# A change to a kernel

A Trainium2 kernel in Tile. Each change is traced through the code before it is run; then its result is given, and at the end why.

## The inputs

From the reference program:

~~~python
D_MODEL = 1024
BATCH = 1
SEQ = 256
DEPTH = 2
GRID_W = 64
CTX_LEN = 256
N_MIXERS = 2
EXPAND = 2
D_INNER = EXPAND * D_MODEL
HG_HEAD_DIM = 128
HG_HEADS = D_INNER // HG_HEAD_DIM
HG_CHUNK = 32
N_HG_LAYERS = (DEPTH + 1) // 2
MLA_NOPE_DIM = 128
MLA_ROPE_DIM = 64
MLA_V_DIM = 128
MLA_HEADS = D_INNER // MLA_V_DIM
MLA_Q_RANK = D_MODEL // 4
MLA_KV_RANK = D_MODEL // 8
MLA_SCALE = (MLA_NOPE_DIM + MLA_ROPE_DIM) ** -0.5
N_MLA_LAYERS = DEPTH // 2
ROPE_THETA = 10000.0
ROPE_AXIS_DIM = MLA_ROPE_DIM // 2
Q_BLOCK = 128
NORM_EPS = 1e-6
N_Q_HEADS = 8
N_KV_HEADS = 2
HEAD_DIM = 64
Q_PER_KV = N_Q_HEADS // N_KV_HEADS
ATTN_WIDTH = N_Q_HEADS * HEAD_DIM
KV_WIDTH = N_KV_HEADS * HEAD_DIM
WINDOW = 128
BLOCK = 128
ROPE_BASE = 10000.0
POOL_GROUPS = 4
POOL_GROUP_DIM = 64
POOL_WIDTH = POOL_GROUPS * POOL_GROUP_DIM
POOL_WINDOWS = (2, 4, 8, 16)
FOURIER_GROUPS = 4
FOURIER_GROUP_DIM = 64
FOURIER_WIDTH = FOURIER_GROUPS * FOURIER_GROUP_DIM
N_BRANCHES = 3
D_FF = 2816
def setup_inputs(seed=0):
    out = dict(first_inputs(seed))
    for name, value in second_inputs(seed + 1).items():
        if name != "x":
            out[name + "_2"] = value
    return out
def setup_inputs(seed=0):
    import zlib
    import numpy as np
    out = dict(_drawn_inputs(seed))
    spreads = {}
    factors = {'mla_qa_norm': 2.774,
     'ctx_2': 4.292,
     'norm_mix_2': 8.0,
     'norm_ffn_2': 8.0,
     'attn_sink_2': 8.0,
     'pool_scale_2': 8.0}
    for name, (base, spread) in spreads.items():
        noise = np.random.default_rng([zlib.crc32(name.encode()), seed]).standard_normal(out[name].shape)
        drawn = base * np.exp(spread * noise) if base else spread * noise
        out[name] = __import__('jax').numpy.asarray(drawn.astype(out[name].dtype))
    for name, factor in factors.items():
        out[name] = (out[name] * factor).astype(out[name].dtype)
    return out
~~~

## The kernel

This version passes the check below. Parts that the changes do not touch are left out, as marked.

~~~python
from contextlib import ExitStack
from types import SimpleNamespace
import numpy as np
import concourse.bass as bass
import concourse.tile as tile
from concourse import mybir
from concourse._compat import with_exitstack
F32 = mybir.dt.float32
F32R = mybir.dt.float32r
I32 = mybir.dt.int32
U8 = mybir.dt.uint8
AF = mybir.ActivationFunctionType
# ... lines 13 to 15 left out
P = 128
DM = 1024
# ... lines 18 to 22 left out
def shape_constants():
# ... lines 24 to 37 left out
    col = (t % 64).astype(f32)
# ... lines 39 to 48 left out
    for g, w in enumerate((2, 4, 8, 16)):
        lo = np.clip(t - w // 2, 0, 256)
        hi = np.clip(t - w // 2 + w, 0, 256)
# ... lines 52 to 68 left out
def tile_two_blocks(ctx: ExitStack, tc: tile.TileContext, I, out: bass.AP):
    nc = tc.nc
    act, dve, pe, pool = nc.scalar, nc.vector, nc.tensor, nc.gpsimd
    tp = lambda name, bufs=1, **kw: tc.tile_pool(name=name, bufs=bufs, **kw)
    ctx.enter_context(tc.manual_schedule())
    const = ctx.enter_context(tp("const"))
# ... lines 75 to 77 left out
    sp = ctx.enter_context(tp("sp", 4))
# ... lines 79 to 81 left out
    RAW, HL = 3, 4
    SRAW, SHL = 7, 6
    LAG, DMA_RATE = 120.0, 360.0
    def bank(kind="mm"):
        p = ps_mm if kind == "mm" else ps_sm
        return p.tile([P, 512], F32, tag="ps" + kind, name="ps" + kind)
    def row4k(name, shape=(P, DM)):
        return sp.tile(list(shape), F32, tag="xn", name=name, bufs=4)
    def row2k(name, shape=(P, 512), dt=F32):
        return sp.tile(list(shape), dt, tag="nh_t", name=name, bufs=3)
    def small(tag, n=16):
        return sp.tile([P, n], F32, tag=tag, name=tag)
# ... lines 94 to 96 left out
    last = [0.0]
# ... lines 98 to 116 left out
        last[0] = max(last[0], end + LAG)
# ... lines 118 to 151 left out
    def dma(dst, src, after=0.0):
# ... lines 153 to 156 left out
        last[0] = max(last[0], busy["dma"] + 2000)
    def mm(o, a, b, start, stop):
        pe.matmul(o, a, b, start=start, stop=stop)
        n = int(np.prod(b.shape[1:]))
        clk[0] = max(clk[0], when(a, b)) + n * (1 if b.dtype == F32R else 4) / 2.4 + 3
        made[id(o.tensor)] = (clk[0] + LAG, o)
# ... lines 163 to 166 left out
    def spawn(gen, delay=0.0):
        chains.append([when(*delay) if isinstance(delay, tuple) else clk[0] + delay, gen, None])
    def tell(key, t=None):
        done[key] = last[0] if t is None else t
    halves = []
    def both(key):
        if key in halves:
            tell(key, 0.0)
        halves.append(key)
    class has:
        def __init__(self, *keys):
            self.keys = keys
        def __call__(self):
            return all(k in done for k in self.keys)
        def due(self):
            return max([done[k] for k in self.keys], default=0.0)
# ... lines 183 to 203 left out
        last[0] = 0.0
# ... lines 205 to 225 left out
        return min(got, key=due) if got else None
# ... lines 227 to 258 left out
    def load_chunk(j, after):
        loaded.append(j)
        raw = place("raw", F32, j, SRAW, RAW)
# ... lines 262 to 268 left out
    def weights_hi():
        for j, (parts, fn, need) in enumerate(plan):
# ... lines 271 to 273 left out
            raw = raws[j]
# ... lines 275 to 277 left out
            else:
                m, n = raw.shape[1], fn or parts[0].shape[1]
                hi = place("hi", F32R, j, SHL, HL)
# ... lines 281 to 283 left out
    def weights_lo():
        for j, (parts, fn, need) in enumerate(plan):
            yield has(("whi", j))
            raw = raws.pop(j)
            if isinstance(fn, tuple):
                parts_of[j] = fn[1](raw, parts_of[j])
            else:
                hi, n = parts_of[j]
                m = hi.shape[1]
                lo = place("lo", F32R, j, SHL, HL)
# ... lines 294 to 297 left out
    class Item:
        def __init__(self, run, chunks=(), need=None, first=None):
            self.run, self.need, self.chunks, self.start = run, need, chunks, first or len(chunks)
# ... lines 301 to 304 left out
    def run_items(items):
        for it in items:
# ... lines 307 to 315 left out
            last[0] = 0.0
            for r in it.run(w):
# ... lines 318 to 322 left out
                last[0] = 0.0
# ... lines 324 to 329 left out
    def mm3(ps, ops, start=True, stop=True, every=0):
# ... lines 331 to 340 left out
    def rsqrt(dst, src, scale, n):
        v, t, z = (small(tag, 4)[:, :n] for tag in ("rs_v", "rs_t", "rs_z"))
        f = (256 / 3) ** 2
        dve.tensor_scalar(v, src, scale * f, EPS * f, ALU.mult, ALU.add)
        dve.tensor_scalar(dst.bitcast(I32), v.bitcast(I32), -0.5, 0x5F3759DF - (1 << 31), ALU.mult, ALU.add)
# ... lines 346 to 352 left out
        dve.scalar_tensor_tensor(z, t, -3.0, dst, ALU.add, ALU.mult)
        times_square(z)
        dve.scalar_tensor_tensor(t, t, -40 / 3, t, ALU.add, ALU.mult)
        dve.scalar_tensor_tensor(dst, t, 80.0, z, ALU.add, ALU.mult)
    def load(name, shape, src, dt=F32, p=const):
# ... lines 358 to 365 left out
    col_rows = [
# ... lines 367 to 370 left out
        [("b_mod", 96, fl(I["b_mod_2"])), ("mix", 16, fl(I["norm_mix_2"])), ("ffn", 16, fl(I["norm_ffn_2"]))],
        [("cw0", 88, cw[0:88]), ("c2", 8, fl(I["c_2"])),
         ("cc2", 8, I["c_ctx_2"].rearrange("(r p) -> r p", p=P)), ("pscale", 4, fl(I["pool_scale_2"]))],
        [("cw1", 88, cw[88:176])], [("cw2", 88, cw[176:264])]]
    col = {}
    def load_cols(idx):
        rows = col_rows[idx]
        n = sum(r[1] for r in rows)
        t = sp.tile([P, P], F32, tag="rows", name="rows", bufs=1)
        o = 0
        for _, k, src in rows:
# ... lines 382 to 384 left out
        ps = bank("sm")
        tr(ps[:, :n], t[:n, :], ident[:n, :n])
        dst = const.tile([P, n], F32, tag=f"cols{idx}", name=f"cols{idx}")
        act.copy(dst, ps[:, :n])
        o = 0
        for name, k, _ in rows:
# ... lines 391 to 400 stand in the diff
            dve.tensor_tensor(st[:, :, 2 * j + 1], sg[:, :8], st[:, :, 2 * j], ALU.subtract)
        cst[cname] = st
    ada_left = []
    def ada(n):
        got = []
        while len(got) < n and ada_left:
            w, cname, bias, b0, mname, j, k = ada_left.pop(0)
# ... lines 408 to 419 stand in the diff
            ps = bank("sm")
            for b in range(4):
                tr(ps[:, 4 * b:4 * b + 4], r[:, b * P:(b + 1) * P], ident[:4, :4])
            t4 = sp.tile([P, 16], F32, tag="ada_t", name="ada_t", bufs=2)
            act.copy(t4, ps[:, :16])
            v = t4.rearrange("p (b v h) -> p b v h", b=4, v=2)
            m = mod[mname][:, 4 * j:4 * j + 4, :]
            dve.tensor_tensor(m, v[:, :, :, 0], v[:, :, :, 1], ALU.add)
            dve.tensor_tensor(m, m, col[bias][:, b0 + 4 * j:b0 + 4 * j + 4].unsqueeze(2).to_broadcast([P, 4, 2]),
                              ALU.add)
            tell((mname, j))
        def run(wk):
            if k2 == 0:
                yield sm_room(1)
                sm_hold(1)
                hold.append(bank("sm"))
            for i in range(2):
                k = 2 * k2 + i
                mm(hold[0][:4, :], cst[cname][:, k, :], wk[i][0], k == 0, False)
                mm(hold[0][:4, :], cst[cname][:, k, :], wk[i][1], False, k == KD - 1)
            if k2 == 3:
                spawn(fin())
            yield 0
        return Item(run, cut(w[k2 * 256:(k2 + 1) * 256, j * 512:(j + 1) * 512]))
    def mods(name, lo, hi):
        return has(*[(name, j) for j in range(lo // 4, (hi + 3) // 4)])
    def gate_rows(g, m, base, vec, name, mul=None):
        t = sp.tile([P, 16], F32, tag="g_c", name="g_c", bufs=2)[:, :8]
        dve.tensor_tensor(t, m[:, base:base + 8, vec], mul, ALU.mult)
        yield
        ps = bank("sm")
        tr(ps[:8, :P], t, ident)
        r = sp.tile([8, P], F32, tag="g_r", name="g_r", bufs=2)
        act.copy(r, ps[:8, :P])
        d = dramp.tile([8, P], F32, tag="d" + name, name="d" + name)
        dma(d, r)
        dma(g, bass.AP(d.tensor, d.offset, [[0, P], [1, DM]]))
        tell("g" + name)
    def mod_cols(gain, m, sc, sh, name):
        A = const.tile([P, 8, 2], F32, tag="A" + name, name="A" + name)
        dve.tensor_scalar(A, m[:, sc:sc + 8, :], 1.0, None, ALU.add)
        dve.tensor_tensor(A, A, gain.unsqueeze(2).to_broadcast([P, 8, 2]), ALU.mult)
        return A, m[:, sh:sh + 8, :]
    sums = {}
    def sq_half(key, i, n, src, hf):
        if key not in sums:
            sums[key] = small("sums", 6)
        yield (src,)
        act.activation(bank("sm"), src[:, hf * 512:hf * 512 + 512], AF.Square,
                       accum_out=sums[key][:, hf * n + i:hf * n + i + 1])
        tell((key, "sq", i, hf))
    def inv_rms(key, n, scale):
        ss, rs = sums.pop(key), small("rs", 2)[:, :n]
        dve.tensor_tensor(ss[:, 4:4 + n], ss[:, 0:n], ss[:, n:2 * n], ALU.add)
        rsqrt(rs, ss[:, 4:4 + n], scale, n)
        return rs
    def norm_rows(src, dst, key, halves=(0, 1)):
        n = len(src)
        for i in range(n):
            for hf in halves:
                spawn(sq_half(key, i, n, src[i], hf))
        yield has(*[(key, "sq", i, hf) for i in range(n) for hf in range(2)])
        rs = inv_rms(key, n, 1.0 / DM)
        for i in range(n):
            if i:
                act.activation(dst[i], src[i], AF.Copy, scale=rs[:, i:i + 1])
            else:
                dve.tensor_scalar(dst[i], src[i], rs[:, i:i + 1], None, ALU.mult)
        yield tuple(dst)
    parts_on = [0]
    def norm_T(xn, AB, vec, h, tks, key, ready=None):
        A, B = AB
# ... lines 492 to 494 left out
        def part(kp):
# ... lines 496 to 499 left out
            ps = bank("sm").rearrange("p (k t) -> p k t", k=m)
# ... lines 501 to 504 left out
            for j in range(m):
                k = m * kp + j
                a, b = A[:, k, vec:vec + 1], B[:, k, vec:vec + 1]
                if kp % 2:
                    dve.tensor_scalar(tm[:, j], ps[:, j], a, b, ALU.mult, ALU.add)
                else:
                    act.activation(tm[:, j], ps[:, j], AF.Identity, bias=b, scale=a)
# ... lines 512 to 516 left out
            tell((key, "T", kp))
            parts_on[0] -= 1
        for kp in range(KD // m):
            spawn(part(kp))
        yield has(*[(key, "T", kp) for kp in range(KD // m)])
        for tk in tks:
            tell((key[0], tk), max(done[key, "T", kp] for kp in range(KD // m)))
    def norm_chain(src, AB, vec, h, tks, name, halves=(0, 1)):
        key = (name, tks)
        xn = [row4k("xn") for _ in tks]
        yield from norm_rows(src, xn, key, halves)
        yield from norm_T(xn, AB(), vec, h, tks, key)
    def gated_half(key, i, n, y, hf, gkey, g):
        yield from sq_half(key, i, n, y, hf)
# ... lines 531 to 534 left out
        tell((key, "g", i, hf))
    def post_norm(y, xi, dst, key, by=1.0):
        n = len(y)
        yield has(*[(key, "g", i, hf) for i in range(n) for hf in range(2)])
        rs = inv_rms(key, n, by * by / DM)
        if by != 1.0:
            dve.tensor_scalar(rs, rs, by, None, ALU.mult)
# ... lines 542 to 554 left out
    st = SimpleNamespace()
# ... lines 556 to 562 left out
    for j in range(6):
        ada_left += [(I["ada_w"][1], "c", "ada_b", 24, "mod1", j, k) for k in range(4)]
    for l in range(2):
        for j in range(12):
            ada_left += [(I["w_mod_2"][l], "c2", "b_mod", 48 * l, f"bmod{l}", j, k) for k in range(4)]
# ... lines 568 to 572 left out
    st.X, st.F, st.q, st.z, st.v, st.y = {}, {}, {}, {}, {}, {}
    def l0_proj(hd, kind, off):
        def run(wk):
            h = hT["a"]
            yield banks(1)
            ps = bank("mm")
            for a, b in (SEGS if hd == 0 and kind in "qf" else ((0, T),)):
                if a == 256:
                    yield has(*pair("h0", 1))
                yield from mm3(ps[:, a:b], [wk[k] + (h[0][:, k, a:b], h[1][:, k, a:b]) for k in range(KD)], every=1)
            fetch(evict(ps), ps)
        def evict(ps):
            if kind == "q":
                qs = st.l0.tile([P, T], F32, tag="qs", name="qs", bufs=2)
# ... lines 587 to 591 left out
            elif kind == "z":
                zs = st.l0.tile([P, T], F32, tag="zs", name="zs", bufs=2)
# ... lines 594 to 598 left out
                tell(("z", hd))
            else:
                d = 0 if kind == "f" else 1
                if d == 0:
                    st.X[hd] = st.l0.tile([P, 4, T], F32, tag="X", name="X", bufs=2)
# ... lines 604 to 608 left out
                act.activation(X[:, ks], ps, AF.Sigmoid, scale=-1.0)
                fetched()
                yield
                dve.tensor_scalar(F[:, d], F[:, d], o, b_, ALU.mult, ALU.add)
                dve.tensor_tensor(X[:, qd], qs, F[:, d], ALU.mult)
                dve.tensor_scalar(X[:, ks], X[:, ks], o, None, ALU.mult)
                if d == 1:
                    spawn(hgrn(hd))
# ... lines 617 to 620 left out
        return Item(run, cut(HW[:, c:c + P]), need)
    def l0_v(hd):
        def run(wk):
            h = hT["a"]
            v = st.l0.tile([P, 4, 256], F32, tag="v", name="v", bufs=2)
            for t2 in range(2):
                yield banks(1)
                ps = bank("mm")
                for i in range(2):
                    t = slice((2 * t2 + i) * P, (2 * t2 + i + 1) * P)
                    yield from mm3(ps[:, i * 256:(i + 1) * 256],
                                   [(h[0][:, k, t], h[1][:, k, t]) + wk[k] for k in range(KD)], every=2)
                    yield 0
                act.copy(v[:, 2 * t2:2 * t2 + 2, :], ps.rearrange("p (i n) -> p i n", i=2))
            for j in range(2):
                st.v[hd + j] = v[:, :, j * P:(j + 1) * P]
                tell(("v", hd + j))
# ... lines 638 to 643 stand in the diff
        def mixed_keys(lv):
            h = 1 << lv
            Km = l0.tile([P, T], F32, tag="Km", name="Km", bufs=2)
            act.copy(Km.rearrange("p (b s i) -> p b s i", s=2, i=h),
                     ap_of(x, 0, [[2 * h, T // (2 * h)], [3 * T + h, 2], [1, h]]))
            return Km
        Km = mixed_keys(0)
        yield (Kd, Km)
        ps = bank("sm")
        for c in range(4):
            mm(ps[:, c * P:(c + 1) * P], Kd[:, c * P:(c + 1) * P], qs[:, c * P:(c + 1) * P], True, True)
        A = l0.tile([P, 4, P], F32, tag="A", name="A", bufs=2)
        dve.tensor_tensor(A, ps.rearrange("p (c t) -> p c t", c=4),
                          ident.unsqueeze(1).to_broadcast([P, 4, P]), ALU.mult)
        Tl = st.F.pop(hd)
        for lv in range(7):
            h = 1 << lv
            nb = T // (2 * h)
            ps = bank("sm")
# ... lines 663 to 667 left out
            dve.tensor_tensor(xs[:, 2:4, :, 1], xs[:, 2:4, :, 1],
                              t[:, :, :, 0].unsqueeze(3).to_broadcast([P, 2, nb, h]), ALU.mult)
            dve.tensor_tensor(xs[:, 0:2, :, 0], xs[:, 0:2, :, 0],
                              t[:, :, :, 1].unsqueeze(3).to_broadcast([P, 2, nb, h]), ALU.mult)
            Tl = l0.tile([P, 2, max(nb, 8)], F32, tag=f"T{lv + 1}", name="Tn", bufs=1)[:, :, :nb]
            dve.tensor_tensor(Tl, t[:, :, :, 0], t[:, :, :, 1], ALU.mult)
            dve.copy_predicated(A.rearrange("p c t -> p (c t)"),
                                st.lvl[:, lv].rearrange("p c t -> p (c t)"), ps)
            if lv < 6:
# ... lines 677 to 682 stand in the diff
        for s in range(2):
            ca, cb = slice(2 * s * P, 2 * s * P + P), slice(2 * s * P + P, 2 * s * P + 2 * P)
            mm(ps[:, (2 * s) * P:(2 * s + 1) * P], x[:, 0, ca], x[:, 2, cb], True, True)
            mm(ps[:, (2 * s + 1) * P:(2 * s + 2) * P], x[:, 3, cb], x[:, 1, ca], True, True)
        ao = l0.tile([P, 4, P], F32, tag="Ao", name="Ao", bufs=1)
        act.copy(ao, ps.rearrange("p (c t) -> p c t", c=4))
# ... lines 689 to 694 left out
        ps = bank("sm")
        for i, (sl, c) in enumerate(((0, 0), (0, 1), (3, 0), (3, 1))):
            tr(ps[:, i * P:(i + 1) * P], x[:, sl, c * P:(c + 1) * P], ident)
        kt = l0.tile([P, 4, P], F32, tag="kt", name="kt", bufs=1)
        act.copy(kt, ps.rearrange("p (c t) -> p c t", c=4))
        yield
        ps = bank("sm")
# ... lines 702 to 704 left out
        S = l0.tile([P, 2, P], F32, tag="S", name="S", bufs=1)
        act.copy(S, ps[:, :256].rearrange("p (d t) -> p d t", d=2))
        yield
        O = bank("sm")
        for c in range(4):
            o = O[:, c * P:(c + 1) * P]
            s, i = divmod(c, 2)
            mm(o, A[:, c, :], v[:, c, :], True, False)
# ... lines 713 to 717 left out
        tell(("O", hd), 0.0)
        ssq, rs = small("hg_ss", 4), small("hg_rs", 4)
# ... lines 720 to 722 left out
        rsqrt(rs[:, :4], ssq[:, :4], 1.0 / P, 4)
        dve.tensor_tensor(on, O.rearrange("p (c t) -> p c t", c=4),
                          rs[:, :4].unsqueeze(2).to_broadcast([P, 4, P]), ALU.mult)
# ... lines 726 to 728 left out
        ps = bank("sm")
        for c in range(4):
            tr(ps[:, c * P:(c + 1) * P], on[:, c], ident)
        dve.scalar_tensor_tensor(zs, ps, col["ogain"], zs, ALU.mult, ALU.mult)
# ... lines 733 to 737 left out
        st.y[hd] = (yh, yl)
        tell(("hg", hd))
    def l0_out(g, hf):
        def run(wk):
            ys = [st.y[4 * g + i] for i in range(4)]
            for tk in range(4):
                yield from l0_rows(ys, tk, hf, wk, g == 0)
            both(("out0", g))
        return Item(run, cut(I["hg_w_out"][0][4 * g * P:(4 * g + 4) * P, hf * 512:hf * 512 + 512]),
                    has(*[("hg", 4 * g + i) for i in range(4)]))
    def l0_rows(ys, tk, hf, wk, first=False):
        yield banks(1)
        ps = bank("mm")
        yield from mm3(ps, rows_ops(ys, tk, wk), every=1)
# ... lines 752 to 754 left out
        else:
            dve.tensor_tensor(o, o, ps, ALU.add)
        yield 0
    def l0_last():
        def run(wk):
            ys = [st.y[12 + i] for i in range(4)]
            quiet[0] = True
            for tk in (2, 3, 0, 1):
                g = group(tk)
                for hf in range(2):
                    if len(wk) == 4 * hf:
                        yield 4
                    yield from l0_rows(ys, tk, hf, wk[4 * hf:4 * hf + 4])
                    spawn(gated_half(("x0", g), tk - g[0], len(g), xr[tk], hf, f"gate0{tk // 2}",
                                     lambda s=tk // 2: st.G0[s]))
                if tk == g[-1]:
                    spawn(post0(g))
            tell(("out0", 3), 0.0)
        w = I["hg_w_out"][0][12 * P:, :]
        return Item(run, cut(w[:, 0:512]) + cut(w[:, 512:1024]), has(*[("hg", 12 + i) for i in range(4)]), 2)
    def post0(g):
        src = [x_in(tk) for tk in g]
        rows = [xr[tk] for tk in g]
        if g[0] == 0:
            yield has(*pair("h1", 1))
        yield from post_norm(rows, src, rows, ("x0", g))
        if g[0] == 2:
            hT["b"] = new_h()
        yield mods("mod1", 0, 16)
        yield from norm_chain(rows, lambda: st.AB1, 1 - g[0] // 2, hT["b"], g, "h1")
    def items_of(order, make):
        got = []
        for name in order.split():
            got += ada(1) if name == "A" else [make[name[0]](int(name[1:] or 0))]
# ... lines 789 to 794 left out
    st.qn, st.qp, st.qa, st.wv, st.zz, st.ym = {}, {}, {}, {}, {}, {}
    def l1_qa():
        def run(wk):
            h = hT["b"]
            st.qa_r = row2k("qa_r", (P, 2, 256))
            for tk in range(2):
                yield has(("h1", tk + 2))
                quiet[0] = False
                l1_rows(h, tk + 2, wk, st.qa_r[:, tk], slice(0, 256))
                yield 0
            spawn(l1_qa_chain())
        return Item(run, cut(MW[:, 0:256]))
    def l1_kv():
        def run(wk):
            h = hT["b"]
            st.kv_r = st.l1.tile([P, 4, 256], F32, tag="qn0", name="kv_r", bufs=1)
            for tk in (2, 3, 0, 1):
                yield has(("h1", tk))
                l1_rows(h, tk, wk, st.kv_r[:, tk, 0:192], slice(64, 256))
                yield 0
            spawn(l1_kv_chain())
        return Item(run, cut(MW[:, 192:448]))
    def l1_rows(h, tk, w, dst, cols):
        t = slice(tk * P, tk * P + P)
        ps = bank("mm")
        mm3_(ps[:, :256], [(h[0][:, k, t], h[1][:, k, t]) + w[k] for k in range(KD)])
        act.copy(dst, ps[:, cols])
# ... lines 822 to 828 stand in the diff
        rsqrt(rs[:, 0:4], ss[:, 0:4], 1.0 / 128, 4)
        dve.tensor_tensor(kv_r[:, :, 0:128], kv_r[:, :, 0:128],
                          rs[:, 0:4].unsqueeze(2).to_broadcast([P, 4, 128]), ALU.mult)
        kp = row2k("kp", (P, 4, 1, 2, 64))
        for tk in range(4):
            src = kv_r[:, tk, 128:192].unsqueeze(1)
            if tk < 2:
# ... lines 836 to 840 left out
        ps = bank("sm")
# ... lines 842 to 844 left out
        dve.tensor_scalar(tm, ps, col["kvan"], None, ALU.mult)
        split(st.kvT[0], st.kvT[1], tm)
        ps = bank("sm")
        for tk in range(4):
            tr(ps[:, tk * P:(tk + 1) * P], kp[:, tk].rearrange("p a b c -> p (a b c)"), ident)
        kh = row2k("kh", dt=F32R)
        act.copy(kh, ps)
        dve.tensor_copy(st.kst[0:64], kh[0:64])
        dve.tensor_tensor(st.kst[64:128], ps[64:128], kh[64:128], ALU.subtract)
        tm = row2k("tm2", (P, 4, 128))
        dve.tensor_tensor(tm, kv_r[:, :, 0:128], st.kvg.unsqueeze(1).to_broadcast([P, 4, 128]), ALU.mult)
        split(st.kvR[0], st.kvR[1], tm)
# ... lines 857 to 863 stand in the diff
        rsqrt(rs[:, 0:2], ss[:, 0:2], 1.0 / 256, 2)
        dve.tensor_tensor(qa_r, qa_r, rs[:, 0:2].unsqueeze(2).to_broadcast([P, 2, 256]), ALU.mult)
        yield
        ps = bank("sm")
        for k in range(2):
            for tk in range(2):
                tr(ps[:, k * 256 + tk * P:k * 256 + (tk + 1) * P], qa_r[:, tk, k * P:(k + 1) * P], ident)
        tm = row2k("tm", (P, 2, 256))
        for k in range(2):
            dve.tensor_scalar(tm[:, k], ps[:, k * 256:(k + 1) * 256], col["qan"][:, k:k + 1], None, ALU.mult)
        split(st.qaT[0], st.qaT[1], tm)
        tell("qa")
    def rope_mla(dst, src, tk, nh):
        c = st.rope1[:, tk, 0].unsqueeze(1).to_broadcast([P, nh, 32])
        s = st.rope1[:, tk, 1].unsqueeze(1).to_broadcast([P, nh, 32])
        t = [st.l1.tile([P, 4, 32], F32, tag=f"rp{i}", name=f"rp{i}", bufs=1)[:, :nh] for i in range(4)]
# ... lines 880 to 884 left out
        for j in range(2):
            dve.tensor_tensor(dst[:, :, j, 0:32], t[0], t[1], ALU.subtract)
            dve.tensor_tensor(dst[:, :, j, 32:64], t[2], t[3], ALU.add)
    def l1_q(g):
        def run(wk):
            l1, qaT = st.l1, st.qaT
            qv = [tuple(a.rearrange("p (h c) -> p h c", c=192) for a in w) for w in wk]
            qr = [row2k("qr", (P, 4, 2, 64)) for _ in range(2)]
            for tk in range(2):
                ps = bank("mm")
                t = slice(tk * P, tk * P + P)
                yield from mm3(ps[:, :256], [(qaT[0][:, k, t], qaT[1][:, k, t],
                                              qv[k][0][:, :, 128:192], qv[k][1][:, :, 128:192]) for k in range(2)])
                rope_mla(qr[tk], ps[:, :256].rearrange("p (h c) -> p h c", c=64), tk, 4)
                yield 0
            qn = [l1.tile([P, 4, 256], F32R, tag=f"qn{i}", name=f"qn{i}", bufs=1) for i in range(2)]
            for i2 in range(2):
                ps = bank("mm")
                for j in range(2):
                    i = 2 * i2 + j
                    yield from mm3(ps[:, j * 256:(j + 1) * 256],
                                   [(qv[k][0][:, i, 0:128], qv[k][1][:, i, 0:128], qaT[0][:, k], qaT[1][:, k])
                                    for k in range(2)])
                    yield 0
                sl = slice(2 * i2, 2 * i2 + 2)
                split(qn[0][:, sl], qn[1][:, sl], ps.rearrange("p (i t) -> p i t", i=2))
            st.qn[g] = qn
            spawn(l1_qp_chain(g, qr), tuple(qr))
        need = [("abs", g - 1)] if g else []
        need += [("at", 4 * (g - 1) - 1)] if g > 1 else []
        return Item(run, cut(I["mla_w_qb"][0][:, g * 768:(g + 1) * 768]), has("kv", "qa", *need))
    def l1_qp_chain(g, qr):
# ... lines 917 to 919 left out
        for tk in range(2):
            ps = bank("sm")
# ... lines 922 to 926 left out
        st.qp[g] = qp
        tell(("qp", g))
    def l1_kvw(g):
        def hi(raw):
            l1 = st.l1
            v = raw.rearrange("p (h s c) -> p h s c", s=2, c=128)
            wk = l1.tile([P, 4, P], F32, tag="wk", name="wk", bufs=1)
            wv = [l1.tile([P, 4, P], F32R, tag=f"wv{i}", name=f"wv{i}", bufs=2) for i in range(2)]
            act.copy(wk, v[:, :, 0])
            act.copy(wv[0], v[:, :, 1])
            return wk, wv
        def lo(raw, w):
            wk, wv = w
            v = raw.rearrange("p (h s c) -> p h s c", s=2, c=128)
            dve.tensor_tensor(wv[1], v[:, :, 1], wv[0], ALU.subtract)
            return [w]
        def run(w):
            (wk, wv), = w
            st.wv[g] = wv
            ps = bank("mm")
            for i in range(4):
                tr(ps[:, i * P:(i + 1) * P], wk[:, i], ident)
            wt = [st.l1.tile([P, 4, P], F32R, tag=f"wt{i}", name=f"wt{i}", bufs=1) for i in range(2)]
            split(wt[0], wt[1], ps.rearrange("p (i t) -> p i t", i=4))
            spawn(l1_abs_chain(g, wt), tuple(wt))
            yield 0
# ... lines 953 to 973 left out
        def run(wk):
            h = hT["b"]
            z = st.l1.tile([P, 2, 256], F32, tag="z", name="z", bufs=3)
            ps = bank("mm")
            for j in range(2):
                m = slice(j * P, j * P + P)
                yield from mm3(ps[:, j * 256:(j + 1) * 256],
                               [(wk[k][0][:, m], wk[k][1][:, m], h[0][:, k, 256:], h[1][:, k, 256:])
                                for k in range(KD)], every=2)
                yield 0
            v = ps.rearrange("p (a b) -> p a b", a=2)
            act.activation(z, v, AF.Tanh, scale=0.5)
            dve.scalar_tensor_tensor(z, z, 1.0, v, ALU.add, ALU.mult)
            for j in range(2):
                st.zz[2 * pr + j] = z[:, j]
                tell(("zz", 2 * pr + j))
        return Item(run, cut(MW[:, 448 + pr * 256:448 + (pr + 1) * 256]),
                    has(("at", 2 * pr - 5)) if pr > 2 else None)
    def l1_head(hd):
# ... lines 993 to 1003 left out
        sc = [bank("sm") for _ in range(2)]
        for tk, ps in enumerate(sc):
# ... lines 1006 to 1012 left out
        for tk, ps in enumerate(sc):
# ... lines 1014 to 1045 left out
        ps = bank("sm")
# ... lines 1047 to 1056 left out
        ps = bank("sm")
# ... lines 1058 to 1068 left out
        st.ym[hd] = (yh, yl)
# ... lines 1070 to 1072 left out
        def run(wk):
            ys = [st.ym[4 * g + i] for i in range(4)]
            for tk in range(2):
                ps = bank("mm")
                yield from mm3(ps, rows_ops(ys, tk, wk), every=1)
                o = xr[tk][:, cols]
                if g == 0:
                    act.copy(o, ps)
                else:
                    dve.tensor_tensor(o, o, ps, ALU.add)
                yield 0
                if g == 3:
                    g_ = group(2 + tk)
                    spawn(gated_half(("x1", g_), 2 + tk - g_[0], len(g_), xr[tk], hf, "gate1", lambda: st.G1))
                    if hf == 1 and 2 + tk == g_[-1]:
                        spawn(post1(g_))
            both(("out1", g))
        return Item(run, cut(I["mla_w_out"][0][4 * g * P:(4 * g + 4) * P, cols]),
                    has(*[("at", 4 * g + i) for i in range(4)]))
    def post1(g):
        rows = [xr[tk] for tk in g]
# ... lines 1094 to 1099 left out
        st.G1 = row4k("G1")
# ... lines 1101 to 1104 left out
        st.ABm[0] = mod_cols(col["mix"][:, 0:8], mod["bmod0"], 8, 0, "m0")
# ... lines 1106 to 1120 left out
    st.ABm, st.ABf = {}, {}
    def b2_items(l):
        last = l == 1
# ... lines 1124 to 1129 left out
        bm = f"bmod{l}"
# ... lines 1131 to 1164 left out
            def run(wk):
                h = hT[hk]
                for tk in (2, 3, 0, 1) if last else tks:
                    yield has((hkey, tk))
                    yield from kv(h, wk[0:KD], tk)
                    if tk in tks:
                        if len(wk) == KD:
                            yield 4
                        yield from q(h, wk[KD:], 0, tk)
                spawn(k_chain())
            return Item(run, cut(W[:, 0:256]) + cut(W[:, 256:512]), None, 2)
        def q1():
            def run(wk):
                for tk in tks:
                    yield from q(hT[hk], wk, 1, tk)
# ... lines 1180 to 1212 left out
            def run(wk):
                ps = bank("mm")
                yield from wT(hk, wk, ps, t0, T)
                if kind == "u":
                    spawn(pool_chain(j, ps))
                else:
                    fT = row2k("fT")[:, :N]
                    act.copy(fT, ps[:, :N])
                    spawn(four_chain(j, fT), (fT,))
                yield 0
# ... lines 1223 to 1268 left out
        def head(hd):
# ... lines 1270 to 1287 left out
            for kind, tk0, nk in kinds:
                p_ = row4k("p2", (P, 2, 512))
                s8 = small("b_st", 8)
                if kind == "lat":
                    sc = [bank("sm"), bank("sm")]
                else:
                    b = bank("sm")
                    sc = [b[:, 0:256], b[:, 256:512]]
# ... lines 1296 to 1299 left out
                if kind == "lat":
                    for i in range(2):
                        b0 = 384 if i == 0 else 256
# ... lines 1303 to 1373 left out
            def run(w):
                s_ = L.sg[b, m] = L.yp[:, m] if b == 1 else row2k("sg")[:, :N]
                yield from gate(s_, w)
                yield 0
            need = has(("kst", l), ("q", l, 0), ("q", l, 1), *branches) if b == 1 and not last else all_h
            return Item(run, gate_chunks(b, m), need)
        def merge_pf(m2):
            def run(w):
                for j in range(2):
                    s_, s2 = L.yp[:, m2 + j], L.sg.pop((2, m2 + j))
                    times(s_, w[j:4:2], L.plT)
                    yield 0
                    times(s2, w[4 + j:8:2], L.foT)
                    dve.tensor_tensor(s_, s_, s2, ALU.add)
                    yield 0
            mc = slice(m2 * P, m2 * P + 2 * P)
            return Item(run, [([I["w_br_pool_2"][l][:, mc], I["w_br_four_2"][l][:, mc]], P, None)], has(*branches))
        def merge_a(m2):
            def run(w):
                for j in range(2):
                    s_ = L.sg.pop((0, m2 + j))
                    times(s_, w[j:8:2], L.oT)
                    dve.tensor_tensor(s_, s_, L.yp[:, m2 + j], ALU.add)
                    spawn(evict(m2 + j, s_), (s_,))
                    yield 0
            def evict(m, s_):
# ... lines 1400 to 1402 left out
                tell(("ym", l, m))
            mc = slice(m2 * P, m2 * P + 2 * P)
            return Item(run, [([I["w_br_attn_2"][l][:, mc]], P, None)], has(*[("o", l, i) for i in range(8)]))
        def rows_res(ys, w, nk, g, key, r0=0, skey=None, after=None, single=False, order=tks):
            items, hold = [], {}
            def one(hf, k0, kc):
                cols = slice(hf * 512, hf * 512 + 512)
                def run(wk):
                    if k0 == 0:
                        yield banks(min(3, nt))
                        if nt > 3:
                            yield sm_room(1)
                            sm_hold(1)
                        hold[hf] = [bank("mm" if i < 3 else "sm") for i in range(nt)]
                    yy = [ys(k0 + k) for k in range(kc)]
                    for tk in order:
                        i = tk - tb
                        tt = slice(tk * P - t0, tk * P - t0 + P)
                        ps = hold[hf][i]
                        for k in range(0, kc, 2):
                            if len(wk) == k:
                                yield k // 2 + 1
                            yield from mm3(ps, [(yy[i][0][:, tt], yy[i][1][:, tt]) + wk[i]
                                                for i in range(k, min(k + 2, kc))],
                                           start=k0 + k == 0, stop=k0 + kc == nk and k + 2 >= kc, every=1)
                            yield 0
                        if k0 + kc == nk:
                            yield has(f"g{g}{1 if tk < 2 else 0}")
                            r = row2k("rt")
                            x = xr[tk][:, cols]
                            dve.tensor_tensor(r, ps, L.G[tk // 2][:, cols], ALU.mult)
                            if i == 3:
                                sm_hold(-1)
                            (dve if hf else pool).tensor_tensor(x, x, r, ALU.add)
                            if after is not None:
                                g_ = group(tk, single)
                                spawn(sq_half((skey, g_), tk - g_[0], len(g_), xr[tk], hf))
                                if hf == 1 and tk == g_[-1]:
                                    after(g_)
                        yield 0
                rows = w[k0 * P:(k0 + kc) * P, cols]
                return Item(run, cut(rows), has(*[(key, l, r0 + k0 + k) for k in range(kc)]), 1)
            for k0 in range(0, nk, 2):
                items.append(one(0, k0, min(2, nk - k0)))
            for k0 in range(0, nk - 8, 2):
                items.append(one(1, k0, min(2, nk - 8 - k0)))
            items.append(one(1, nk - 8, 8))
            return items
        def gates(base, name, by):
            yield mods(bm, base, base + 8)
            L.G = [None if last else row4k("gc"), row4k("gl")]
            for v in range(2):
                if L.G[v] is not None:
                    yield from gate_rows(L.G[v], mod[bm], base, 1 - v, f"{name}{1 - v}", by)
        def to_ffn(g):
            if g[0] == tb:
                hT[fk] = new_h()
            spawn(ffn_norm(g))
        def ffn_norm(g):
            yield mods(bm, 24, 40)
            if l not in st.ABf:
                st.ABf[l] = mod_cols(col["ffn"][:, 8 * l:8 * l + 8], mod[bm], 32, 24, f"f{l}")
            yield from norm_chain([xr[tk] for tk in g], lambda: st.ABf[l], 1 - g[0] // 2, hT[fk], g, fkey, ())
        def cwc(w, m):
            r = (l * 3 + w) * 44 + m
            return col[f"cw{r // 88}"][:, r % 88:r % 88 + 1]
        def up_w(m):
            return cut(I["w_up_2"][l][:, m * P:(m + 1) * P])
        def ups_first(ms):
            def run(wk):
                yield banks(3)
                ps = [bank("mm") for _ in ms]
                for s in range(2 - segs, 2):
                    yield has(*pair(fkey, s))
                    for i, m in enumerate(ms):
                        if len(wk) == KD * i:
                            yield i + 1
                        yield from wT(fk, wk[KD * i:KD * i + KD], ps[i], 256 * s, 256 * s + 256)
                        if s == 1:
                            fetch(evict(m, ps[i]), ps[i])
                        yield 0
            return Item(run, [c for m in ms for c in up_w(m)], None, 1)
        def up(m):
            def run(wk):
                yield banks(1)
                ps = bank("mm")
                yield from wT(fk, wk, ps, t0, T)
                fetch(evict(m, ps), ps)
                yield 0
            return Item(run, up_w(m), has(*[k for s in range(2 - segs, 2) for k in pair(fkey, s)]))
        def evict(m, ps):
            a = L.ff.tile([P, segs, 256], F32, tag="conv", name="conv", bufs=6)
            pv = ps[:, :N].rearrange("p (s t) -> p s t", s=segs)
            act.activation(a, pv, AF.Copy, scale=cwc(1, m))
            yield
            dve.scalar_tensor_tensor(a[:, :, 1:], pv[:, :, :255], cwc(0, m), a[:, :, 1:], ALU.mult, ALU.add)
            dve.scalar_tensor_tensor(a[:, :, :255], pv[:, :, 1:], cwc(2, m), a[:, :, :255], ALU.mult, ALU.add)
            fetched()
            L.val[m] = a
            if m >= NF:
                val = L.val[m - NF]
                yield
                sg = L.ff.tile([P, segs, 256], F32, tag="fsg", name="fsg", bufs=2)
                act.activation(sg, a, AF.Sigmoid)
                dve.tensor_tensor(val, val, a, ALU.mult)
                yield
                dve.tensor_tensor(val, val, sg, ALU.mult)
                yh = L.ff.tile([P, N], F32R, tag="yh", name="yh", bufs=13)
                yl = L.ff.tile([P, N], F32R, tag="yl", name="yl", bufs=13)
# ... lines 1512 to 1517 left out
                tell(("yf", l, m - NF))
        def down(g, after):
            r0 = g * 11
            return rows_res(lambda i: L.yf[r0 + i], I["w_down_2"][l][r0 * P:(r0 + 11) * P, :],
                            11, f"b{l}g2", "yf", r0, f"hm{l + 1}", after, last, tks if last else (2, 3, 0, 1))
# ... lines 1523 to 1528 left out
        def to_next(g):
            if l == 1:
                spawn(final(g))
# ... lines 1532 to 1534 left out
            spawn(next_norm(g))
        def next_norm(g):
            yield mods("bmod1", 0, 16)
            if 1 not in st.ABm:
                st.ABm[1] = mod_cols(col["mix"][:, 8:16], mod["bmod1"], 8, 0, "m1")
            yield from norm_chain([xr[tk] for tk in g], lambda: st.ABm[1], 1 - g[0] // 2, hT["m1"], g, "hm1", ())
        downs = [down(0, None), down(1, to_next)]
        L.ffn = items_of(FFN[l], {
            "U": lambda n: ups_first((0, NF, 1)), "v": up, "g": lambda n: up(NF + n),
            "d": downs[0].__getitem__, "e": downs[1].__getitem__})
        def table(name, shape, src):
            n = int(np.prod(shape))
            if last:
# ... lines 1548 to 1557 left out
        def phase():
            L.tables = 0
            with tp(f"mx{l}", reuse_waits="tile") as mx:
                L.oT, L.plT, L.foT = ([mx.tile([P, n, N], F32R, tag=f"{nm}{i}", name=f"{nm}{i}") for i in range(2)]
                                      for nm, n in (("oT", 4), ("plT", 2), ("foT", 2)))
                L.yp = mx.tile([P, 8, N], F32, tag="yp", name="yp")
                with tp(f"mac{l}", reuse_waits="tile") as mac:
# ... lines 1565 to 1575 left out
                    with tp(f"mq{l}", reuse_waits="tile") as mq:
# ... lines 1577 to 1587 left out
                        with tp(f"ma{l}", 2, reuse_waits="tile") as ma:
                            L.ma = ma
                            for hd in range(8):
                                spawn(head(hd))
                            run_items(L.mix1)
                            until(has(*[("o", l, i) for i in range(8)]))
                with tp(f"mb{l}", reuse_waits="tile") as mb:
                    L.ym = [mb.tile([P, 8, N], F32R, tag=f"ym{i}", name=f"ym{i}") for i in range(2)]
                    spawn(gates(16, f"b{l}g1", st.half))
                    run_items(L.mix2)
                    run_items(L.out)
            with tp(f"ff{l}", 2, reuse_waits="tile") as ff:
                L.ff = ff
                spawn(gates(40, f"b{l}g2", st.one), 20000)
# ... lines 1602 to 1604 left out
                run_items(L.ffn)
        register(L.mix1 + L.mix2 + L.out + L.ffn)
        return phase
    def final(g):
        key, (tk,) = ("hm2", g), g
        yield has((key, "sq", 0, 0), (key, "sq", 0, 1))
        rs = inv_rms(key, 1, 1.0 / DM)
        o = row4k("o")
        dve.scalar_tensor_tensor(o, xr[tk], rs, st.nf, ALU.mult, ALU.mult)
        dma(out[0, (tk - 2) * P:(tk - 1) * P, :], o)
    b2_phases = [b2_items(l) for l in range(2)]
    assert not ada_left, len(ada_left)
# ... lines 1617 to 1622 stand in the diff
    for l in range(2):
        mod[f"bmod{l}"] = const.tile([P, 48, 2], F32, tag=f"bmod{l}", name=f"bmod{l}")
    st.half = const.tile([P, 16], F32, tag="half", name="half")[:, :8]
    dve.memset(st.half, 0.5)
    st.one = const.tile([P, 8], F32, tag="one", name="one")
    dve.memset(st.one, 1.0)
    hT["a"] = new_h()
    def first_norm(xs):
        for g in (0, 1), (2, 3):
            spawn(rows0([xs[tk] for tk in g], g))
        for hf in range(2):
            yield has(("mod0", hf), ("mod0", 2 + hf))
            c = slice(4 * hf, 4 * hf + 4)
            dve.tensor_scalar(A0[:, c], mod["mod0"][:, 8 + 4 * hf:12 + 4 * hf], 1.0, None, ALU.add)
            dve.tensor_tensor(A0[:, c], A0[:, c], col["pre"][:, c].unsqueeze(2).to_broadcast([P, 4, 2]), ALU.mult)
            tell(("AB0", hf))
    def rows0(x, g):
        yield has(("w", 1))
        yield from norm_rows(x, x, ("h0", g))
        yield from norm_T(x, (A0, mod["mod0"][:, 0:8]), 1 - g[0] // 2, hT["a"], g, ("h0", g),
                          lambda k: ("AB0", k // 4))
    def late_cols():
        for i in range(2, 6):
            yield from load_cols(i)
        cond_split("c2", "cc2")
    A0 = const.tile([P, 8, 2], F32, tag="A0", name="A0")
    supply = [weights_hi(), weights_lo()]
    with tp("su", reuse_waits="tile") as su:
# ... lines 1651 to 1655 left out
        for gen in supply:
            spawn(gen)
        spawn(first_norm(xs), 2000)
        run_items(setup_items)
    with tp("l0c", reuse_waits="tile") as l0c, tp("l0", 2, reuse_waits="tile") as l0, \
            tp("l0y", 6, reuse_waits="tile") as l0y:
        st.l0, st.l0y = l0, l0y
        st.lvl = l0c.tile([P, 7, 4, P], U8, tag="lvl", name="lvl")
        def l0_consts():
            lbe = l0c.tile([P, 32], F32, tag="lbe", name="lbe")
            dve.tensor_tensor(lbe, col["lb"], col["lb"], ALU.subtract)
# ... lines 1667 to 1673 left out
            dve.tensor_scalar(st.omlb, st.lb, -1.0, 1.0, ALU.mult, ALU.add)
            lvf = row4k("lvf", (P, 7, P))
            dma(lvf, I["k_lvl"])
            dve.tensor_copy(st.lvl, lvf.unsqueeze(2).to_broadcast([P, 7, 4, P]))
        def gates0():
            yield has(("hg", 14))
            yield mods("mod0", 16, 24)
            gt = l0.tile([P, 2, DM], F32, tag="X", name="gt0", bufs=2)
            st.G0 = [gt[:, v] for v in range(2)]
            for v in range(2):
                yield from gate_rows(gt[:, v], mod["mod0"], 16, 1 - v, f"ate0{v}", col["post"][:, 0:8])
            yield mods("mod1", 0, 16)
            st.AB1 = mod_cols(col["pre"][:, 8:16], mod["mod1"], 8, 0, "n1")
        until(has(*pair("h0", 0)))
        l0_consts()
        spawn(late_cols(), 30000)
        spawn(gates0())
        run_items(l0_items)
        until(has(*[(("x0", (0, 1)), "g", i, hf) for i in range(2) for hf in range(2)]))
    with tp("l1", reuse_waits="tile") as l1:
        st.l1 = l1
        st.rope1 = l1.tile([P, 2, 2, 32], F32, tag="rope1", name="rope1")
        dma(st.rope1, I["k_rope1"].rearrange("(a p) s f -> p a s f", p=P))
        st.kvg = sp.tile([P, P], F32, tag="rows", name="kvg", bufs=1)
        spread(I["mla_kva_norm"], st.kvg)
        st.kvT, st.kvR, st.qaT = ([l1.tile(sh, F32R, tag=f"{nm}{i}", name=f"{nm}{i}") for i in range(2)]
                                  for nm, sh in (("kvT", [P, T]), ("kvR", [P, 4, P]), ("qaT", [P, 2, 256])))
        st.kst = l1.tile([P, T], F32R, tag="kst", name="kst")
# ... lines 1702 to 1734 left out
~~~

## The check

Each version is built for the chip and then run in the instruction-level simulator with its race detector on. The run must end, and the outputs must be finite and agree with the reference within bounds. A version can fail by a data race, a semaphore race, a deadlock, NaN or inf, wrong values, a read of memory that it has not written, or a refusal by the build. The simulator fills memory that was never written with NaN and refuses most reads of bytes that still belong to an earlier tile. Tile gives a tile its slot at its first write; tiles of one tag take their slots in the order in which the code first writes them, while other ready work may be reordered; a deadlock over slots is found when the kernel is built. The race detector takes semaphore waits and drains, with what follows from them, as order. Queue order serves between TensorE's matmuls and transposes, except in the row-tile case below; on another engine it does not order a compute instruction's write after an earlier compute instruction's read, whatever the distance. It also counts as data races, when nothing orders them, two engines on one PSUM bank and 32-partition quadrant, reads included; two matmuls from different row tiles of one tiling mode into one bank and quadrant; and two Pool instructions in which different Q7 cores both read or both write the same 16 partitions, the cores being counted from each operand's start partition. A wait on an engine's compute instruction covers its earlier compute instructions. Most reads of SBUF or PSUM bytes last written under another tensor's name are refused, padding included.

## Change 1, to the kernel above

~~~diff
--- before.py
+++ after.py
@@ -391,10 +391,11 @@
             col[name] = dst[:, o:o + k]
             o += k
     cst, mod = {}, {}
+    cfull = {}
     def cond_split(cname, ccname):
         st = const.tile([P, KD, 4], F32R, tag="cond" + cname, name="cond" + cname)
         for j, nm in enumerate((cname, ccname)):
-            sg = small("cs_s", 8)
+            sg = cfull[cname] if j == 0 else small("cs_s", 8)
             act.activation(sg[:, :8], col[nm], AF.Sigmoid)
             dve.tensor_tensor(sg[:, :8], sg[:, :8], col[nm], ALU.mult)
             act.copy(st[:, :, 2 * j], sg[:, :8])
@@ -408,12 +409,53 @@
             got.append((w, cname, bias, b0, mname, j, k))
         return [ada_one(*g) for g in got]
     ada_open = {}
+    ada_prev = [None, {}]
+    def ada_after(key):
+        if key not in ada_prev[1]:
+            ada_prev[1][key] = has(*ada_prev[0] or ())
+            ada_prev[0] = (key,)
+        return ada_prev[1][key]
+    def latent_only(mname, j):
+        return (mname, j) in (("mod1", 4), ("mod1", 5)) or mname == "bmod1" and j >= 4
+    def ada_lat(w, cname, bias, b0, mname, j, k2):
+        key = (mname, j)
+        free = ada_after(key)
+        def hi(raw):
+            if k2 == 0:
+                ada_open[key] = sp.tile([P, 512], F32, tag="ada_r", name="ada_s", bufs=1)
+                act.activation(ada_open[key], raw[:, :512], AF.Copy, scale=cfull[cname][:, 0:1])
+            return ada_open[key]
+        def lo(raw, acc):
+            for i in range(2):
+                k = 2 * k2 + i
+                if k:
+                    dve.scalar_tensor_tensor(acc, raw[:, i * 512:(i + 1) * 512], cfull[cname][:, k:k + 1], acc,
+                                             ALU.mult, ALU.add)
+            return [acc]
+        def fin(acc):
+            ps = bank("sm")
+            for b in range(4):
+                mm(ps[:, b:b + 1], acc[:, b * P:(b + 1) * P], st.one[:, 0:1], True, True)
+            c = b0 + 4 * j
+            dve.tensor_tensor(mod[mname][:, 4 * j:4 * j + 4, 0], ps[:, 0:4], col[bias][:, c:c + 4], ALU.add)
+            tell(key)
+            yield
+        def run(wk):
+            if k2 == 3:
+                spawn(fin(wk[0]), (wk[0],))
+            yield 0
+        rows = w[k2 * 256:(k2 + 1) * 256, j * 512:(j + 1) * 512]
+        return Item(run, [([rows], (hi, lo), free if k2 == 0 else None)])
     def ada_one(w, cname, bias, b0, mname, j, k2):
+        if latent_only(mname, j):
+            return ada_lat(w, cname, bias, b0, mname, j, k2)
+        free = ada_after((mname, j))
         if (mname, j) not in ada_open:
             ada_open[mname, j] = []
         hold = ada_open[mname, j]
         def fin():
-            r = sp.tile([4, 512], F32, tag="ada_r", name="ada_r", bufs=1)
+            yield free
+            r = sp.tile([P, 512], F32, tag="ada_r", name="ada_r", bufs=1)[:4, :]
             act.copy(r, hold[0][:4, :])
             sm_hold(-1)
             yield
@@ -638,6 +680,8 @@
         return Item(run, cut(HW[:, 2048 + hd * P:2048 + hd * P + 256]), has(("hg", hd - 3)) if hd >= 4 else None)
     def hgrn(hd):
         l0 = st.l0
+        if hd:
+            yield has(("lvl", hd - 1))
         x, qs = st.X[hd], st.q[hd]
         Kd = l0.tile([P, T], F32, tag="Km", name="Kd", bufs=2)
         dve.tensor_tensor(Kd, x[:, 0], x[:, 3], ALU.add)
@@ -677,6 +721,7 @@
                 yield (x,)
                 Km = mixed_keys(lv + 1)
             yield (x, Km)
+        tell(("lvl", hd), 0.0)
         if hd:
             yield has(("O", hd - 1))
         ps = bank("sm")
@@ -822,7 +867,7 @@
     def l1_kv_chain():
         l1 = st.l1
         kv_r = st.kv_r
-        ss, rs = small("pn_ss", 4), small("pn_rs", 4)
+        ss, rs = small("hg_ss", 4), small("hg_rs", 4)
         jk = bank("sm")
         for tk in range(4):
             act.activation(jk[:, tk * P:(tk + 1) * P], kv_r[:, tk, 0:128], AF.Square, accum_out=ss[:, tk:tk + 1])
@@ -857,7 +902,7 @@
         tell("kv")
     def l1_qa_chain():
         qa_r = st.qa_r
-        ss, rs = small("pn_ss", 4), small("pn_rs", 4)
+        ss, rs = small("hg_ss", 4), small("hg_rs", 4)
         jk = bank("sm")
         for tk in range(2):
             act.activation(jk[:, :256], qa_r[:, tk], AF.Square, accum_out=ss[:, tk:tk + 1])
@@ -1617,6 +1662,7 @@
     for i in range(2):
         for _ in load_cols(i):
             pass
+    cfull["c"], cfull["c2"] = (const.tile([P, 32], F32, tag="cf" + nm, name="cf" + nm)[:, :8] for nm in ("c", "c2"))
     cond_split("c", "cc")
     for nm in ("mod0", "mod1"):
         mod[nm] = const.tile([P, 24, 2], F32, tag=nm, name=nm)
~~~

### Trace

1. The hunks in the diff's order.
 - `cond_split`: for `j == 0` the silu of the condition goes to `cfull[cname]` instead of a `cs_s` small.
 - New `ada_after`, `latent_only` and `ada_lat`: vector-side accumulation in tag `ada_r` (bufs=1), four one-column matmuls in an `sm` bank, and a write of `mod[mname][:, 4j:4j+4, 0]`.
 - `ada_one`: dispatches to `ada_lat`, `fin` waits on `free`, and `ada_r` becomes a [P, 512] tile cut to 4 rows.
 - `hgrn`: waits for `("lvl", hd-1)` and tells `("lvl", hd)` after the level loop.
 - `l1_kv_chain` and `l1_qa_chain`: tags `pn_ss`/`pn_rs` become `hg_ss`/`hg_rs`.
 - Setup: two const tiles `cfc` and `cfc2`, [P, 32] F32, cut to 8 columns.

2. `cfull` writers. `act.activation(sg[:, :8], col[nm], AF.Sigmoid)` and then the in-place multiply write all 8 columns of the cut under the tile's own name. For "c" this happens in setup, right after the dictionary is filled. For "c2" it happens in `late_cols`, spawned early in layer 0 after a delay. The latent keys that use "c2" are `bmod1` with j >= 4. `ada_left` is popped in order: 2 keys of mod0, 6 keys of mod1, then 12 of bmod0, then bmod1. Each latent first chunk waits on the previous key, and the chain runs through bmod0 and bmod1 j 0..3, which read `cst["c2"]`. So `cfull["c2"]` is written before its first read. Closed.

3. Space. Each const tile adds 128 bytes per partition, 256 in all. `ada_r` stays at 512*4 = 2048 bytes per partition. The two `pn` tags go away. There is no growth worth summing.

4. Arithmetic of `ada_lat`. At k2 = 0, `hi` writes acc = raw[:, :512]*c[:, 0]. `lo` skips k = 0 and adds k = 1 from raw[:, 512:1024]. At k2 = 1, k = 2 and 3 are added; at k2 = 3, k = 6 and 7. That covers all eight row blocks once, if raw lays out two row blocks of 512; the layout line in `load_chunk` is left out. The scalars are [P, 1] fp32, legal for both engines, and all operands are in SBUF from partition 0.

5. `fin` of the latent path. `mm(ps[:, b:b + 1], acc[:, b*P:(b+1)*P], st.one[:, 0:1], True, True)` gives lhsT.T @ rhs = the sum over 128 partitions of each of 128 columns, shape [128, 1]. With b = 0..3, columns 0..3 of one bank are written. Each start clears flags over the whole bank but not data, as the Trainium skill's PSUM page says, so the earlier columns survive. `st.one` is memset in setup before any item runs. The DVE add reads PSUM columns 0..3 and `col[bias]`: one PSUM tensor, legal.

6. Does the one slot of `ada_r` deadlock? A latent key's first chunk carries `free`, the previous key. That key's `fin` needs only its own items, which were constructed and planned earlier. An ordinary `fin` does `yield free` before its tile, and its previous key likewise lies earlier. For mod1 j=4 the tile is first written in `hi` of k2=0, after mod1 j=3 has been told; for j=5, after j=4 was told. Later chunks of the same key only update acc. The chain is linear with no edge back. The handling of `need` in `weights_hi` is partly left out; the printed shape of a plan triple, (parts, fn, need), fits.

7. `hgrn` gate. hd=1 waits for ("lvl", 0), hd=15 for ("lvl", 14). Head hd-1 tells its key before it waits for ("O", hd-2), so the told key depends on nothing of head hd. There is no cycle. The tile order of `Km` and the `T{lv}` tags becomes strictly by head.

8. Renamed smalls. `hg_ss` and `hg_rs` are [P, 16] F32 with 4 slots from `sp`; the kv and qa chains write columns 0..3 or 0..1 and read the same ones. The shapes agree with `small("hg_ss", 4)`. Closed.

9. Now the half that is no longer written. The old `fin` did `dve.tensor_tensor(m, v[:, :, :, 0], v[:, :, :, 1], ALU.add)` over `m = mod[mname][:, 4j:4j+4, :]`, both vectors. The latent `fin` writes only index 0. So mod1 columns 16..23 and bmod1 columns 16..47 have index 1 unwritten. Who reads index 1 there?
 - mod1: the printed `mod_cols(col["pre"][:, 8:16], mod["mod1"], 8, 0, "n1")` reads columns 0..15, j 0..3, still full. The reader for G1 is left out.
 - bmod1, `gates(16)` and `gates(40)`: for the last layer `L.G[0]` is None, so only v = 1 runs, vec = 0. Written.
 - bmod1, `next_norm`: columns 0..15, full.
 - bmod1, `ffn_norm`: `mod_cols(col["ffn"]..., mod[bm], 32, 24, ...)` begins with `dve.tensor_scalar(A, m[:, sc:sc + 8, :], 1.0, None, ALU.add)`. With sc = 32 this reads columns 32..39 with both indices. Those are j = 8 and 9, both latent only, so 8 elements per partition at index 1 have no writer.

10. Is there another writer for them? `mod[f"bmod{l}"] = const.tile([P, 48, 2], ...)` has no memset after it in the printed setup; the memsets there touch only `st.half` and `st.one`. The base kernel needed none, since every j wrote both indices. The tile is in `const`, its own slot for the whole kernel. The read is one DVE operand over both indices, so the unwritten elements are certainly consumed.

11. Does the stray value matter for the output? The last layer's groups start at 2 or 3, so `vec = 1 - g[0] // 2` = 0 and `A[:, k, 1]` is not used afterwards. The output might stay finite, but the read itself is of never-written memory, filled with NaN, and the check refuses that. The following `dve.tensor_tensor(A, A, gain...)` would carry the NaN on within A.

12. Weighing. Slots, chain order, gates and tag merges close. The `ffn_norm` read of bmod1 columns 32..39 at index 1 occurs on every schedule. The forecast is an uninitialised read in layer 1's `mod_cols`; a report as NaN on the way is the nearest alternative.

Verdict before the run: it reads memory that it has not written, or goes out of bounds (chance of passing: 7 in 100).

### Result

The version read memory that it had not written, or went out of bounds.

~~~text
RuntimeError: Attempt to read data for sbuf tensor bmod1_120 (id: 22) accessed memory that's partially uninitialized
~~~

## Trying a fix

Step 9 found this: the message's `bmod1_120` is the `bmod1` tile, whose columns 32..39 at index 1 `mod_cols` reads unwritten. The latent `fin` should fill both indices: that covers every reader, `mod1` included, with no early memset or separate `mod_cols`.

~~~diff
--- before.py
+++ after.py
@@ -438,5 +438,6 @@
                 mm(ps[:, b:b + 1], acc[:, b * P:(b + 1) * P], st.one[:, 0:1], True, True)
             c = b0 + 4 * j
-            dve.tensor_tensor(mod[mname][:, 4 * j:4 * j + 4, 0], ps[:, 0:4], col[bias][:, c:c + 4], ALU.add)
+            dve.tensor_tensor(mod[mname][:, 4 * j:4 * j + 4, :], ps[:, 0:4].unsqueeze(2).to_broadcast([P, 4, 2]),
+                              col[bias][:, c:c + 4].unsqueeze(2).to_broadcast([P, 4, 2]), ALU.add)
             tell(key)
             yield
~~~

One add now writes 8 elements per partition instead of 4, before `tell(key)`, so `ffn_norm` finds columns 32..39 whole. No tile, bank or wait is added, and PSUM still supplies one operand. Index 1 holds a copy of the latent value, which the printed last-layer readers never use. The remaining risk is a left-out reader that wants the context value, or a fault later in layer 1 that the stop hid. Chance of passing: 85 in 100.

The patched version passed the check.

The run confirms that with both indices written by the latent `fin` the check passes; the patched version was not run on a chip. The patch cures the fault: the missing values now have a writer before `tell(key)`, with no wait or tile added. The printed last-layer readers never use index 1 beyond `mod_cols`, so on a chip the patch should change no value that they use: it makes the read a defined one, as the check demands, and does not mend a result. It gives up only the one-index write of the final add; the vector-side accumulation stays. Since `mod1` is filled too, the run does not show whether a left-out reader needed that.

## Why change 1 failed

Most reads of memory that no instruction has written are refused, this DVE operand's among them, whether or not the values are used later; the rule comes from the check and the message. Waiting cannot supply a missing write. Before the change the ordinary `fin` wrote `m` at both indices for every j.

On a chip the stray values should do no harm: both operations in `mod_cols` are elementwise, and `norm_T` takes `A[:, k, vec:vec + 1]` and the same slice of B, with vec 0 for groups starting at 2 or 3. That is from the code; not run.

The trace in hindsight. The forecast was right. Steps 9 and 10 decided it, and they hold: the one-index write against the two-index read, with no other printed writer. Step 8 gives the wrong shape: 16 is only the default of `small`, and the printed calls `small("hg_ss", 4)` and `small("hg_rs", 4)` make tiles of [P, 4]. The columns used, 0..3 or 0..1, fit in that, so its conclusion that the renamed tiles agree does not change. Step 4 rested on the left-out layout in `load_chunk`, and step 6 on the partly left-out handling of `need`. The patched version's pass settles these for the simulator: the layout gives values within bounds, and the chain builds without deadlock. Step 11 says the groups start at 2 or 3; the lines fixing them for `ffn_norm` are left out, though any group starting at 2 or 3 gives vec 0. Step 9 left open the G1 reader of `mod1`, and the run does not settle what it reads, because the patched version writes both indices there as well.

To carry over. When a change stops writing one half of a tile because its values are unused, check every reader for operands that still span both halves, including helpers that compute both and select one later.
